# A change to a kernel

A Trainium2 kernel in Tile. Each change is traced through the code before it is run; then its result is given, and at the end why.

## The inputs

From the reference program:

~~~python
D_MODEL = 1024
BATCH = 1
SEQ = 2048
DEPTH = 2
EPS = 1e-6
D_LRU = 384
LRU_HEADS = 6
LRU_HEAD_DIM = D_LRU // LRU_HEADS
CONV_WIDTH = 4
LRU_C = 8.0
MLA_HEADS = 6
QK_NOPE_DIM = 64
QK_ROPE_DIM = 32
V_HEAD_DIM = 64
D_MLA = MLA_HEADS * V_HEAD_DIM
Q_LORA_RANK = 384
KV_LORA_RANK = 256
ROPE_BASE = 10000.0
Q_BLOCK = 128
POOL_WINDOWS = (2, 4, 8, 16)
POOL_GROUP_DIM = 64
D_POOL = POOL_GROUP_DIM * len(POOL_WINDOWS)
D_MIX = D_LRU + D_MLA + D_POOL
IN_SIZES = (D_LRU, D_LRU, Q_LORA_RANK, KV_LORA_RANK, QK_ROPE_DIM, D_MLA, D_POOL, D_POOL)
D_IN = sum(IN_SIZES)
kernel_name = "hybrid_lru_mla_pool_trunk"
_drawn_inputs = setup_inputs
def setup_inputs(seed: int = 0) -> dict:
    key = jax.random.key(seed)
    ks = jax.random.split(key, 20)
    def nrm(k, shape, scale):
        return scale * jax.random.normal(k, shape, jnp.float32)
    u = jax.random.uniform(ks[9], (DEPTH, D_LRU), jnp.float32, minval=0.9, maxval=0.999)
    s = u ** (1.0 / LRU_C)
    lru_lambda = jnp.log(s) - jnp.log1p(-s)
    return {
        "x": nrm(ks[0], (BATCH, SEQ, D_MODEL), 1.0),
        "norm_g": 1.0 + nrm(ks[1], (DEPTH, D_MODEL), 0.02),
        "w_in": nrm(ks[2], (DEPTH, D_MODEL, D_IN), D_MODEL ** -0.5),
        "conv_w": nrm(ks[3], (DEPTH, CONV_WIDTH, D_LRU), CONV_WIDTH ** -0.5),
        "conv_b": nrm(ks[4], (DEPTH, D_LRU), 0.01),
        "w_rg": nrm(ks[5], (DEPTH, LRU_HEADS, LRU_HEAD_DIM, LRU_HEAD_DIM), LRU_HEAD_DIM ** -0.5),
        "b_rg": nrm(ks[6], (DEPTH, D_LRU), 0.01),
        "w_ig": nrm(ks[7], (DEPTH, LRU_HEADS, LRU_HEAD_DIM, LRU_HEAD_DIM), LRU_HEAD_DIM ** -0.5),
        "b_ig": nrm(ks[8], (DEPTH, D_LRU), 0.01),
        "lru_lambda": lru_lambda,
        "q_norm_g": 1.0 + nrm(ks[10], (DEPTH, Q_LORA_RANK), 0.02),
        "w_uq": nrm(ks[11], (DEPTH, Q_LORA_RANK, MLA_HEADS * (QK_NOPE_DIM + QK_ROPE_DIM)), Q_LORA_RANK ** -0.5),
        "kv_norm_g": 1.0 + nrm(ks[12], (DEPTH, KV_LORA_RANK), 0.02),
        "w_ukv": nrm(ks[13], (DEPTH, KV_LORA_RANK, MLA_HEADS * (QK_NOPE_DIM + V_HEAD_DIM)), KV_LORA_RANK ** -0.5),
        "w_pool": nrm(ks[14], (DEPTH, len(POOL_WINDOWS), POOL_GROUP_DIM, POOL_GROUP_DIM), POOL_GROUP_DIM ** -0.5),
        "pool_scale": 1.0 + nrm(ks[15], (DEPTH, D_POOL), 0.1),
        "w_out": nrm(ks[16], (DEPTH, D_MIX, D_MODEL), D_MIX ** -0.5),
        "final_norm_g": 1.0 + nrm(ks[17], (D_MODEL,), 0.02),
    }
def setup_inputs(seed=0):
    import zlib
    import numpy as np
    out = dict(_drawn_inputs(seed))
    spreads = {}
    factors = {'norm_g': 3.911,
     'b_rg': 8.0,
     'b_ig': 8.0,
     'q_norm_g': 8.0,
     'kv_norm_g': 8.0,
     'final_norm_g': 2.876}
    for name, (base, spread) in spreads.items():
        noise = np.random.default_rng([zlib.crc32(name.encode()), seed]).standard_normal(out[name].shape)
        drawn = base * np.exp(spread * noise) if base else spread * noise
        out[name] = __import__('jax').numpy.asarray(drawn.astype(out[name].dtype))
    for name, factor in factors.items():
        out[name] = (out[name] * factor).astype(out[name].dtype)
    return out
~~~

## The kernel

This version passes the check below. Parts that the changes do not touch are left out, as marked.

~~~python
import numpy as np
import concourse.bacc as bacc
import concourse.bass as bass
import concourse.tile as tile
from concourse import mybir
from concourse.bass_utils import run_bass_kernel_spmd
F32 = mybir.dt.float32
F32R = mybir.dt.float32r
F16 = mybir.dt.float16
BF16 = mybir.dt.bfloat16
I32 = mybir.dt.int32
AF = mybir.ActivationFunctionType
ALU = mybir.AluOpType
AX = mybir.AxisListType
PSUM = bass.MemoryType.PSUM
DRAM = bass.MemoryType.DRAM
L = 2
D = 1024
S = 2048
C = 512
NC = S // C
KD = D // 128
EPS = 1e-6
LN64 = float(np.log(64.0))
QK_SCALE = float(96.0 ** -0.5)
NZW = 6
RATES = (6, 5, 5)
WARM = 34
PT = 4
YG = 4
NL = 17
HL = 1
QE = 2
MP = (2, 2, 2, 2)
UL = 3
FINE = 2
BANKS = {"mm": 3, "ax": 2, "sm": 1, "po": 1, "su": 1}
PAR = {}
NPAR = 0
# ... lines 40 to 42 left out
RUNITS = [((p, c), (p, c + 1)) for p in range(3) for c in range(0, NC, 2)]
MAGIC = float(0x5F3759DF)
VH = 129
VW = 6 * VH
QB = 129
def body(nc, tc, a, ctx):
    pool = lambda name, side, **kw: tc.tile_pool(name=name, bufs=1, side=side, reuse_waits="tile", **kw)
    cst = ctx.enter_context(pool("cst", "left"))
    big = ctx.enter_context(pool("big", "left"))
    zwp = ctx.enter_context(pool("zwp", "left"))
    tp = ctx.enter_context(pool("tp", "left"))
    psum = ctx.enter_context(tc.tile_pool(name="psum", bufs=1, space=PSUM))
    dram = ctx.enter_context(tc.tile_pool(name="dram", bufs=1, space=DRAM))
    zwt = [zwp.tile([128, 8 * VW], F16, name=f"zw{i}") for i in range(2)]
    def T(name, dt=F32):
        return tp.tile([128, 512], dt, tag="t", bufs=7, name=name)
    def PS(tag, name):
        return psum.tile([128, 512], F32, tag=tag, bufs=BANKS[tag], name=name)
    def dbg(key, shape):
        if key in a:
            return a[key]
        return dram.tile(shape, F32, name=key)
    idb = cst.tile([128, 128], BF16, name="idb")
    mkk = cst.tile([128, 128], BF16, name="mkk")
    mkq = cst.tile([128, 512], BF16, name="mkq")
    on22 = cst.tile([128, 128], F32R, name="on22")
    ones = on22[:].bitcast(F32)
    idt = cst.tile([128, 128], F32, name="idt")
    junk = cst.tile([128, 512], BF16, name="junk")
    tiny = cst.tile([128, 2], F32, name="tiny")
    nm = cst.tile([128, 32], F16, name="nm")
    gp = cst.tile([128, L, 3, 4], F32, name="gp")
    par = cst.tile([128, NPAR], F32, name="par")
    gs = cst.tile([128, L, KD], F32, name="gs")
    hsc = cst.tile([128, L, 2], F32, name="hsc")
    hinv = cst.tile([128, L], F32, name="hinv")
    gsq = cst.tile([128, L], F32, name="gsq")
    def view(name, *shape):
        o, n = PAR[name]
        v = par[:, o : o + n]
        if len(shape) == 2:
            return v.rearrange("p (a b) -> p a b", a=shape[0])
        if len(shape) == 3:
            return v.rearrange("p (a b c) -> p a b c", a=shape[0], b=shape[1])
        return v
# ... lines 88 to 96 left out
    def masks():
        idf = T("idf")
        nc.sync.dma_start(idf[:, 0:384], a["masks"])
        nc.vector.tensor_copy(idb[:], idf[:, 0:128])
        nc.vector.tensor_copy(mkq[:, 384:512], idf[:, 128:256])
        nc.vector.tensor_copy(mkk[:], idf[:, 256:384])
# ... lines 103 to 128 left out
    def step(item):
        try:
            item[0] = clock[0] + max(1, next(item[1]))
        except StopIteration:
            side.remove(item)
    def spawn(gen):
        item = [clock[0], gen]
        side.append(item)
        step(item)
    def tick():
        clock[0] += 1
        for item in list(side):
            if item[0] <= clock[0]:
                step(item)
    fine = []
    def between():
        if fine and next(fine[0], None) is None:
            fine.pop(0)
    def pow2(ss, out):
        hb = tp.tile([128, 2], I32, tag="p2h", bufs=4, name="hb")
        o = out.bitcast(I32)
        if ss.shape[1] > 1:
            nc.vector.tensor_reduce(out[:, 0:1], ss, AX.X, ALU.add)
            ss = out[:, 0:1]
        nc.vector.tensor_scalar(o[:, 0:1], ss.bitcast(I32), 24, None, ALU.logical_shift_right)
        nc.vector.tensor_scalar(hb[:, 0:1], o[:, 0:1], -1.0, 203.0, ALU.mult, ALU.add)
        nc.vector.tensor_scalar(hb[:, 1:2], o[:, 0:1], 51.0, None, ALU.add)
        nc.vector.tensor_scalar(o, hb[:], 23, None, ALU.logical_shift_left)
    def gains():
        ps = PS("sm", "pp")
        for l in range(L):
            nc.scalar.activation(junk[:, 0:KD], ng[:, l, :], AF.Square, accum_out=gsq[:, l : l + 1])
        nc.tensor.matmul(ps[:, 0:L], ones, gsq[:], start=True, stop=True)
        for l in range(L):
            pow2(ps[:, l : l + 1], hsc[:, l, :])
            nc.vector.tensor_scalar(gs[:, l, :], ng[:, l, :], hsc[:, l, 0:1], 2.0 ** -4, ALU.mult, ALU.mult)
            nc.vector.tensor_scalar(hinv[:, l : l + 1], hsc[:, l, 1:2], 2.0 ** 4, None, ALU.mult)
    def small(name, n=2, dt=F32, bufs=4):
        return cst.tile([128, n], dt, tag=name, bufs=bufs, name=name)
    def prep(srcs, gains, outs, sc, tag="sm", done=None):
        raws = []
        ssq = tp.tile([128, 8], F32, tag="ssq", bufs=4, name="ssq")
        for src in srcs:
            kp, n = src.shape[1], src.shape[2]
            raw = T("raw")
            r = raw[:, 0 : kp * n].rearrange("p (k n) -> p k n", k=kp)
            nc.sync.dma_start(r, src)
            raws.append((raw, r, kp, n))
        yield 1
        for i, (raw, r, kp, n) in enumerate(raws):
            if gains is not None:
                nc.gpsimd.tensor_tensor(r, r, gains[i].unsqueeze(2).broadcast_to([128, kp, n]), ALU.mult)
            nc.scalar.activation(
                junk[:, 0 : kp * n], raw[:, 0 : kp * n], AF.Square, accum_out=ssq[:, i : i + 1]
            )
        yield 1
        ps = PS(tag, "pp")
        n = len(raws)
        nc.tensor.matmul(ps[:, 0:n], ones, ssq[:, 0:n], start=True, stop=True)
        pow2(ps[:, 0:n], sc)
        for (raw, r, kp, n), (hi, lo) in zip(raws, outs):
            nc.scalar.activation(hi, r, AF.Copy, scale=sc[:, 0:1])
            nc.vector.scalar_tensor_tensor(lo, r, sc[:, 0:1], hi, ALU.mult, ALU.subtract)
        if done is not None:
            done()
    def halve(acc, hi, lo):
        nc.scalar.activation(hi, acc, AF.Copy)
        nc.vector.tensor_tensor(lo, acc, hi.bitcast(F32), ALU.subtract)
        return hi, lo
    def colsum(ps, parts):
        for n, x in enumerate(parts):
            nc.tensor.matmul(ps, on22[:], x, start=n == 0, stop=n == 1)
    def rsqrt_compact(psrc, n, post):
        tr = T("tr")
        w = psrc.shape[1]
        nc.vector.transpose(tr[:, 0:w], psrc)
        v = tp.tile([128, w // 32], F32, tag="rv", bufs=3, name="rv")
        y = tp.tile([128, w // 32], F32, tag="ry", bufs=8, name="ry")
        t = tp.tile([128, w // 32], F32, tag="rt", bufs=3, name="rt")
        nc.vector.tensor_scalar(
            v[:], tr[:, 0:w].rearrange("p (b j) -> p b j", j=32)[:, :, 0], 1.0 / n, EPS, ALU.mult, ALU.add
        )
        nc.vector.tensor_scalar(t[:].bitcast(I32), v[:].bitcast(I32), 1, None, ALU.logical_shift_right)
        nc.vector.tensor_scalar(
            y[:].bitcast(I32), t[:].bitcast(I32), -1.0, MAGIC, ALU.mult, ALU.add
        )
        for i in range(3):
            nc.vector.tensor_tensor(t[:], y[:], y[:], ALU.mult)
            nc.vector.scalar_tensor_tensor(t[:], t[:], -0.5, v[:], ALU.mult, ALU.mult)
            nc.vector.scalar_tensor_tensor(y[:], t[:], 1.5, y[:], ALU.add, ALU.mult)
        if post != 1.0:
            nc.vector.tensor_scalar(y[:], y[:], post, None, ALU.mult)
        return y
    def rows(name, n, bufs):
        return tp.tile([128, n], F32, tag=name, bufs=bufs, name=name)
# ... lines 224 to 236 left out
    def spread(y, rb):
        nc.vector.transpose(
            rb.rearrange("p (b j) -> p b j", j=32), y[:].unsqueeze(2).broadcast_to([128, y.shape[1], 32])
        )
    ydr = [dbg(f"y{l}", [KD, 128, S]) for l in range(L)]
    sgd = [dbg(f"sg{l}", [3, 128, S]) for l in range(L)]
    krd = [dram.tile([NC, 32, 2, C], F16, name=f"kr{l}") for l in range(L)]
    wodr = [dram.tile([2, KD, 128, 2, 512], F16, name=f"wo{l}") for l in range(L)]
    xdr = [dbg(f"x{l}", [S, D]) for l in range(L)]
    PASSES = ((0, 0), (0, 1), (1, 0))
    CS = [slice(c * C, (c + 1) * C) for c in range(NC)]
    swap = [(i + 16) % 32 for i in range(32)]
    def piece(c, i):
        r = c * C + 128 * (i // 2)
        return slice(r, r + 128), slice(512 * (i % 2), 512 * (i % 2) + 512)
    def layer_start(l, rinv):
        zt = pool("zt", "right")
        st = {"l": l, "zw": {}, "zt": zt, "zp": zt.__enter__(), "x": a["x"] if l == 0 else xdr[l - 1]}
        hab = [big.tile([128, 2, KD, S // 2], F16, tag=t, name="h" + t) for t in "AB"]
        st["h"] = lambda i, k, c: hab[c // 2][:, i, k, C * (c % 2) : C * (c % 2) + C]
        def LT(name, dt=F32):
            return st["zp"].tile([128, 528], dt, tag="l", bufs=NL, name=name)
        st["LT"] = LT
        def hstage(c, pace, room=None):
            xs = []
            for i in range(8):
                xk = LT("xk")[:, 0:C] if room is None else room[i]
                r, f = piece(c, i)
                nc.sync.dma_start(xk, st["x"][r, f])
                xs.append(xk)
            if pace and room is None:
                yield 1
            if l == 0:
                ss = rows("ss", 8, 2)
                for i, x in enumerate(xs):
                    nc.scalar.activation(junk[:], x, AF.Square, accum_out=ss[:, i : i + 1])
                    if pace and i == 3 and c and room is None:
                        yield 1
                y = rsqrt_rows(ss[:])
            else:
                y = rinv[c]
            for i, x in enumerate(xs):
                w = y[:, i // 2 : i // 2 + 1]
                if i % 2:
                    nc.scalar.activation(x, x, AF.Copy, scale=w)
                else:
                    nc.vector.tensor_scalar(x, x, w, None, ALU.mult)
            for k in range(KD):
                ps = PS(("po", "su")[k % 2], "ht")
                for t in range(4):
                    nc.tensor.transpose(
                        ps[:, 128 * t : 128 * t + 128], xs[2 * t + k // 4][:, 128 * (k % 4) : 128 * (k % 4) + 128], idt[:]
                    )
                hi, lo, g = st["h"](0, k, c), st["h"](1, k, c), gs[:, l, k : k + 1]
                nc.scalar.activation(hi, ps[:], AF.Copy, scale=g)
                nc.vector.scalar_tensor_tensor(lo, ps[:], g, hi, ALU.mult, ALU.subtract)
                if pace and k % 2:
                    yield 1
        st["hstage"] = hstage
        return st
    ZSETS = ((0, 3, 15, 16, 17), (1, 4, 11, 13), (2, 5, 12, 14), (6, 7), (8, 9, 10))
    ZORDER = tuple(m for z in ZSETS for m in z)
    def zweight(st, m, tag="sm"):
        l = st["l"]
        x = ZORDER.index(m) % NZW
        w = zwt[x // 3][:, 2048 * (x % 3) : 2048 * (x % 3) + 2048].rearrange("p (i k n) -> p i k n", i=2, k=KD)
        sc = small("zsc", 4, bufs=16)
        st["zw"][m] = (w, sc)
        def done():
            nc.vector.tensor_tensor(sc[:, 2:3], sc[:, 1:2], hinv[:, l : l + 1], ALU.mult)
            nc.vector.tensor_scalar(sc[:, 3:4], sc[:, 2:3], 0.5, None, ALU.mult)
        ks = (slice(0, 4), slice(4, 8))
        return prep(
            [a["win"][l, m, :, k, :] for k in ks],
            None,
            [(w[:, 0, k, :], w[:, 1, k, :]) for k in ks],
            sc[:, 0:2],
            done=done,
            tag=tag,
        )
    zbank = [0]
    def zgroup(st, m, c, few):
        w, sc = st["zw"][m]
        zbank[0] += 1
        ps = PS("mm" if few else ("mm", "mm", "po", "mm", "su")[zbank[0] % 5], "zps")
        n = 0
        for k in range(KD):
            for i, j in PASSES:
                nc.tensor.matmul(
                    ps[:], w[:, i, k, :], st["h"](j, k, c), start=n == 0, stop=n == 3 * KD - 1
                )
                n += 1
            if k % FINE == FINE - 1:
                between()
        return ps, sc
    def layer(st):
        l = st["l"]
        last = l + 1 == L
        LT = st["LT"]
        mlq = pool("mlq", "left")
        mq = mlq.__enter__()
        mlk = pool("mlk", "left")
        mp = mlk.__enter__()
        lsa = mq.tile([128, 11, 528], F32, tag="cqh", name="lsa")
        lsb = mp.tile([128, 7, 528], F32, tag="ckh", name="lsb")
        ssy = cst.tile([128, NC, KD], F32, tag="ssy", bufs=2, name="ssy")
        def emit_y(y, k, c):
            nc.sync.dma_start(ydr[l][k, :, CS[c]], y)
            nc.scalar.activation(junk[:], y, AF.Square, accum_out=ssy[:, c, k : k + 1])
        groups = []
        for z in ZSETS:
            groups += [(m, c) for c in range(NC) for m in z]
            if z == (6, 7):
                groups.append(("kr", 0))
        uses = {m: [g for g, (n, _) in enumerate(groups) if n == m] for m in ZORDER}
        begin = {}
        for p in range(len(ZORDER)):
            m = ZORDER[p]
            if m in st["zw"]:
                continue
            free = uses[ZORDER[p - NZW]][-1] + 1 if p >= NZW else 0
            begin.setdefault(max(free, uses[m][0] - 6), []).append(m)
        gws = []
        def lru_weights():
            for j in range(3):
                gr = T("gr")
                g3 = gr[:, 0:256].rearrange("p (g m) -> p g m", g=2)
                nc.sync.dma_start(g3, a["wg"][l, j])
                gw = mq.tile([128, 2, 2, 128], F32R, tag="wq", bufs=3, name="gw")
                nc.scalar.activation(gw[:, 0], g3, AF.Copy)
                nc.vector.tensor_tensor(gw[:, 1], g3, gw[:, 0].bitcast(F32), ALU.subtract)
                gws.append(gw)
        def parted(x):
            xs = LT("xa", F32R)[:, 0:C], LT("xb", F32R)[:, 0:C]
            for t, h, o in ((xs[0], slice(0, 64), slice(64, 128)), (xs[1], slice(64, 128), slice(0, 64))):
                nc.scalar.activation(t[h], x[h], AF.Copy)
                nc.vector.tensor_tensor(t[o], x[h], t[h].bitcast(F32), ALU.subtract)
            return xs
        halo = cst.tile([128, 3, 4], F32, tag="halo", bufs=1, name="halo")
        nc.vector.memset(halo[:], 0.0)
        def scratch(c, n):
            x = 6 * (c % 2) + n
            return lsa[:, x, 0:C] if x < 11 else lsb[:, x - 11, 0:C]
# ... lines 380 to 407 left out
        def lru_out(j, c, ps, sc):
            sg = scratch(c, 5)
            nc.scalar.activation(sg, ps[:], AF.Tanh, scale=sc[:, 3:4])
            nc.vector.scalar_tensor_tensor(sg, sg, 1.0, ps[:], ALU.add, ALU.mult)
            yield YG + 1
            tr, ti, tt, hsn = (scratch(c, n) for n in (1, 2, 3, 4))
            nc.vector.scalar_tensor_tensor(ti, tr, 0.5, ti, ALU.mult, ALU.mult)
            nc.vector.tensor_tensor_scan(hsn, tt, ti, halo[:, j, 3:4], ALU.mult, ALU.add)
            nc.vector.tensor_copy(halo[:, j, 3:4], hsn[:, C - 1 : C])
            nc.vector.scalar_tensor_tensor(sg, sg, sc[:, 3:4], hsn, ALU.mult, ALU.mult)
            emit_y(sg, j, c)
        pws = {}
        H = 15
        def pool_weights(j):
            gr = T("gr")
            nc.sync.dma_start(gr[:, 0:128], a["wp"][l, j])
            pw = LT("pw", F32R)[:, 0:256].rearrange("p (i m) -> p i m", i=2)
            nc.scalar.activation(pw[:, 0], gr[:, 0:128], AF.Copy)
            nc.vector.tensor_tensor(pw[:, 1], gr[:, 0:128], pw[:, 0].bitcast(F32), ALU.subtract)
            prev = tp.tile([128, 16], F32, tag="phalo", bufs=2, name="prev")
            nc.vector.memset(prev[:], 0.0)
            pws[j] = (pw, prev)
        pg_ = {}
        def pool_in(j, c, ps, sc):
# ... lines 432 to 456 left out
            pg = PS("ax", "pg")
            for n, (i, q) in enumerate(PASSES):
                nc.tensor.matmul(pg[:], pw[:, i, :], (xh, xl)[q][:, 0:C], start=n == 0, stop=n == 2)
            sg, yf, done = pg_[j, c]
            nc.vector.scalar_tensor_tensor(sg, sg, yf[:, 0:1], pg[:], ALU.mult, ALU.mult)
            emit_y(sg, 6 + j, c)
        def pool_gate(j, c, ps, sc):
            sg = LT("sg")[:, 0:C]
            nc.scalar.activation(sg, ps[:], AF.Tanh, scale=sc[:, 3:4])
            nc.vector.scalar_tensor_tensor(sg, sg, 1.0, ps[:], ALU.add, ALU.mult)
            yf = small("yf", 1, bufs=4)
            nc.vector.tensor_tensor(yf[:], sc[:, 3:4], pscl[:, l, j : j + 1], ALU.mult)
            pg_[j, c] = (sg, yf, None)
            return
            yield
        hats = {}
        lat = {}
        def latent(kind, i, c, ps, sc):
            n = 2 if kind == "k" else 3
            if kind not in hats:
                nm = "ckh" if kind == "k" else "cqh"
                hats[kind] = (mp if kind == "k" else mq).tile([128, 2, n, S], F16, tag=nm, name=nm)
            hat = hats[kind]
            raw = LT("raw")[:, 0:C]
            nc.scalar.activation(raw, ps[:], AF.Copy, scale=sc[:, 2:3])
            if i == 0:
                lat[kind, c] = ([], LT("acc")[:, 0:C])
                nc.scalar.activation(lat[kind, c][1], raw, AF.Square)
            else:
                sq = LT("sq")[:, 0:C]
                nc.scalar.activation(sq, raw, AF.Square)
                nc.vector.tensor_tensor(lat[kind, c][1], lat[kind, c][1], sq, ALU.add)
            raws, acc = lat[kind, c]
            raws.append(raw)
            if i < n - 1:
                return
            parts = halve(acc, LT("sqh", F32R)[:, 0:C], LT("sql", F32R)[:, 0:C])
            yield 2
            pn = PS("sm", "pn")
            colsum(pn[:], parts)
            y = rsqrt_compact(pn[:], 128 * n, 512.0)
            rb = acc
            spread(y, rb)
            for i, r in enumerate(raws):
                nc.vector.tensor_tensor(r, r, rb, ALU.mult)
                nc.scalar.activation(hat[:, 0, i, CS[c]], r, AF.Copy)
                nc.vector.tensor_tensor(hat[:, 1, i, CS[c]], r, hat[:, 0, i, CS[c]], ALU.subtract)
                yield 1
            lat[kind, c] = "done"
        wr = mp.tile([128, 2, KD, 32], F16, tag="wr", name="wr")
        krt = mp.tile([128, 2, 512], F16, tag="krt", name="krt")
        def krope():
            ps = PS("ax", "krp")
            n = 0
            for k in range(KD):
                for i, j in PASSES:
                    for c in range(NC):
                        nc.tensor.matmul(
                            ps[32 * c : 32 * c + 32, :],
                            wr[:, i, k, :],
                            st["h"](j, k, c),
                            start=n == 0,
                            stop=n == 3 * KD - 1,
                            tile_position=(0, 32 * c),
                        )
                    n += 1
            kr, ksw = LT("kr")[:, 0:C], LT("ksw")[:, 0:C]
            ct, sn = LT("ct")[:, 0:C], LT("sn")[:, 0:C]
            nc.sync.dma_start(ct, a["cosk"])
            nc.sync.dma_start(sn, a["sink"])
            nc.scalar.activation(kr, ps[:], AF.Copy, scale=sig[:, 3:4])
            nc.vector.stream_shuffle(ksw, kr, mask=swap)
            nc.gpsimd.tensor_tensor(kr, kr, ct, ALU.mult)
            nc.gpsimd.tensor_tensor(ksw, ksw, sn, ALU.mult)
            nc.vector.tensor_tensor(kr, kr, ksw, ALU.add)
            nc.scalar.activation(krt[:, 0, :], kr, AF.Copy)
            nc.vector.tensor_tensor(krt[:, 1, :], kr, krt[:, 0, :], ALU.subtract)
            nc.sync.dma_start(krd[l].rearrange("c r i x -> (c r) i x"), krt[:])
        wk = mp.tile([128, 2, 2, 384], F16, name="wk")
        wv = mp.tile([128, 2, 2, 384], F16, name="wv")
        wq = []
        ksc, vsc, qsc, rsc = (small(n, 2, bufs=2) for n in ("ksc", "vsc", "qsc", "rsc"))
        sig = small("sig", 6, bufs=2)
        gbf = small("gbf", 3, bufs=2)
        def key_weights():
            yield from prep(
                [a["wukv"][l, :, i : i + 1, 0:384] for i in range(2)],
                [kg[:, l, i : i + 1] for i in range(2)],
                [(wk[:, 0, i : i + 1, :], wk[:, 1, i : i + 1, :]) for i in range(2)],
                ksc[:],
            )
            yield 1
            yield from prep([a["wkr"][l]], None, [(wr[:, 0], wr[:, 1])], rsc[:])
            nc.vector.tensor_scalar(rsc[:, 0:1], rsc[:, 0:1], hsc[:, l, 0:1], 2.0 ** -14, ALU.mult, ALU.mult)
            nc.vector.tensor_scalar(rsc[:, 1:2], rsc[:, 1:2], hsc[:, l, 1:2], 2.0 ** 14, ALU.mult, ALU.mult)
            nc.vector.tensor_scalar(sig[:, 0:1], ksc[:, 0:1], 0.25, None, ALU.mult)
            nc.vector.scalar_tensor_tensor(sig[:, 0:1], rsc[:, 0:1], 0.125, sig[:, 0:1], ALU.mult, ALU.min)
            nc.vector.tensor_scalar(sig[:, 1:2], ksc[:, 1:2], 4.0, None, ALU.mult)
            nc.vector.scalar_tensor_tensor(sig[:, 1:2], rsc[:, 1:2], 8.0, sig[:, 1:2], ALU.mult, ALU.max)
            nc.vector.scalar_tensor_tensor(sig[:, 2:3], ksc[:, 1:2], 2.0 ** -9, sig[:, 0:1], ALU.mult, ALU.mult)
            nc.vector.scalar_tensor_tensor(sig[:, 3:4], rsc[:, 1:2], 2.0 ** -10, sig[:, 0:1], ALU.mult, ALU.mult)
        def value_weights():
            yield from prep(
                [a["wukv"][l, :, i : i + 1, 384:768] for i in range(2)],
                [kg[:, l, i : i + 1] for i in range(2)],
                [(wv[:, 0, i : i + 1, :], wv[:, 1, i : i + 1, :]) for i in range(2)],
                vsc[:],
            )
            nc.vector.tensor_scalar(gbf[:], gbf[:], 4.0, vsc[:, 1:2], ALU.mult, ALU.mult)
        def query_weights():
            ks = (slice(0, 2), slice(2, 3))
            for _ in range(3):
                wq.append(mq.tile([128, 2, 3, 192], F16, tag="wq", bufs=3, name="wq"))
            yield from prep(
                [a["wuq"][l, p, :, k, :] for p in range(3) for k in ks],
                [qg[:, l, k] for p in range(3) for k in ks],
                [(wq[p][:, 0, k, :], wq[p][:, 1, k, :]) for p in range(3) for k in ks],
                qsc[:],
            )
            nc.vector.scalar_tensor_tensor(
                sig[:, 4:5], qsc[:, 1:2], 16.0 * QK_SCALE, sig[:, 1:2], ALU.mult, ALU.mult
            )
        def attn_gate(j, c, ps, sc):
            sg = LT("sg")[:, 0:C]
            nc.scalar.activation(sg, ps[:], AF.Tanh, scale=sc[:, 3:4])
            nc.vector.scalar_tensor_tensor(sg, sg, 1.0, ps[:], ALU.add, ALU.mult)
            nc.sync.dma_start(sgd[l][j, :, CS[c]], sg)
            if c == 0:
                nc.vector.tensor_copy(gbf[:, j : j + 1], sc[:, 3:4])
            return
            yield
        kq = []
        def head_tiles(p, where, tag):
            t = where.tile([128, 2, 4, S], F16, tag=tag, name=f"kq{p}")
            kq.append(t)
            nc.gpsimd.memset(t[96:97, :, 0, :], 32768.0)
            for h in range(2):
                for i in range(2):
                    nc.sync.dma_start(
                        t[64:96, h, i, :].rearrange("r (c x) -> r c x", c=NC), krd[l][:, :, i, :].rearrange("c r x -> r c x")
                    )
        def split64(p, i, c, ps, scale):
            t = tp.tile([128, 2, 512], F16, tag="t", bufs=7, name="pq")
            nc.scalar.activation(t[:, 0, :], ps[:], AF.Copy, scale=scale)
            nc.vector.scalar_tensor_tensor(t[:, 1, :], ps[:], scale, t[:, 0, :], ALU.mult, ALU.subtract)
            for h in range(2):
                nc.sync.dma_start(kq[p][0:64, h, i : i + 2, CS[c]], t[64 * h : 64 * h + 64, :, :])
        def keys(p, c, tag):
            ps = PS(tag, "kps")
            for n in range(6):
                k, (i, j) = n // 3, PASSES[n % 3]
                nc.tensor.matmul(
                    ps[:], wk[:, i, k, 128 * p : 128 * p + 128], hats["k"][:, j, k, CS[c]], start=n == 0, stop=n == 5
                )
            split64(p, 0, c, ps, sig[:, 2:3])
        vt = [t[:].rearrange("p (t h x) -> p t h x", t=8, h=6) for t in zwt]
        def values_of(t, tag):
            ps = PS(tag, "vps")
            for n in range(6):
                k, (i, j) = n // 3, PASSES[n % 3]
                nc.tensor.matmul(
                    ps[:, 0:384], hats["k"][:, j, k, 128 * t : 128 * t + 128], wv[:, i, k, :],
                    start=n == 0, stop=n == 5,
                )
            v = vt[t // 8][:, t % 8]
            p3 = ps[:, 0:384].rearrange("p (h x) -> p h x", h=6)
            if t % 8 == 0:
                nc.gpsimd.memset(vt[t // 8][:, :, :, 128:129], 1.0)
            nc.scalar.activation(v[:, :, 64:128], p3, AF.Copy, scale=2.0 ** -11)
            nc.vector.scalar_tensor_tensor(
                v[:, :, 0:64], p3, 2.0 ** -11, v[:, :, 64:128], ALU.mult, ALU.subtract
            )
        def query(p, c, tag):
            ps = PS(tag, "qps")
            for n in range(9):
                k, (i, j) = n // 3, PASSES[n % 3]
                nc.tensor.matmul(
                    ps[:], wq[p][:, i, k, 0:128], hats["q"][:, j, k, CS[c]], start=n == 0, stop=n == 8
                )
            split64(p, 2, c, ps, 2.0 ** -13)
        def q_rope(x, tag):
            units = RUNITS[x]
            ps = PS(tag, "qrp")
            ct, sn, qs = T("ct"), T("sn"), T("qsw")
            nc.sync.dma_start(ct[:], a["rq"][x, 0])
            nc.sync.dma_start(sn[:], a["rq"][x, 1])
            for n in range(9):
                k, (i, j) = n // 3, PASSES[n % 3]
                for u, (p, c) in enumerate(units):
                    nc.tensor.matmul(
                        ps[64 * u : 64 * u + 64, :],
                        wq[p][:, i, k, 128:192],
                        hats["q"][:, j, k, CS[c]],
                        start=n == 0,
                        stop=n == 8,
                        tile_position=(0, 64 * u),
                    )
            nc.vector.stream_shuffle(qs[:], ps[:], mask=swap)
            nc.vector.scalar_tensor_tensor(ct[:], ps[:], 2.0 ** -13, ct[:], ALU.mult, ALU.mult)
            nc.vector.scalar_tensor_tensor(sn[:], qs[:], 2.0 ** -13, sn[:], ALU.mult, ALU.mult)
            nc.vector.tensor_tensor(ct[:], ct[:], sn[:], ALU.add)
            t = tp.tile([128, 2, 512], F16, tag="t", bufs=7, name="pr")
            nc.scalar.activation(t[:, 0, :], ct[:], AF.Copy)
            nc.vector.tensor_tensor(t[:, 1, :], ct[:], t[:, 0, :], ALU.subtract)
            for g, (p, c, h) in enumerate([(p, c, h) for p, c in units for h in range(2)]):
                nc.sync.dma_start(kq[p][64:96, h, 2:4, CS[c]], t[32 * g : 32 * g + 32, :, :])
        def row_max(qc, p, per):
            t = kq[p]
            mx = tp.tile([128, 8, 4], F32, tag="mx", bufs=1, name="mx")
            segs = [(h, j, s) for h in range(2) for j in range(4) for s in range(qc + 1)]
            for x, (h, j, s) in enumerate(segs):
                q0 = qc * C + 128 * j
                n = C if s < qc else 128 * (j + 1)
                pm = PS("ax", "pm")
                nc.tensor.matmul(
                    pm[:, 0:n], t[0:96, h, 2, q0 : q0 + 128], t[0:96, h, 0, s * C : s * C + n], start=True, stop=True
                )
                m = mx[:, 4 * h + j, s : s + 1]
                if s < qc:
                    nc.vector.tensor_reduce(m, pm[:], AX.X, ALU.max)
                else:
                    nc.vector.tensor_tensor_reduce(
                        out=pm[:, 0:n], in0=pm[:, 0:n], in1=mkq[:, C - n : C], op0=ALU.add, op1=ALU.max,
                        scale=1.0, scalar=-3.0e38, accum_out=m,
                    )
                if x % per == per - 1 and x < len(segs) - 1:
                    yield 1
            if qc:
                m8 = tp.tile([128, 8], F32, tag="m8", bufs=1, name="m8")
                nc.vector.tensor_reduce(m8[:], mx[:, :, 0 : qc + 1], AX.X, ALU.max)
                src = m8[:]
            else:
                src = mx[:, :, 0]
            nc.vector.tensor_scalar(nm[:, 0:8], src, -(2.0 ** -15), None, ALU.mult)
            nt = tp.tile([128, 32], F16, tag="nt", bufs=2, name="nt")
            nc.vector.transpose(nt[:], nm[:])
            nd = dram.tile([128, 32], F16, name=f"nm{l}_{qc}_{p}")
            nc.sync.dma_start(nd[:], nt[:])
            rows = nd[:].rearrange("(g r) x -> r g x", g=4)
            for h in range(2):
                nc.sync.dma_start(
                    t[96:97, h, 2, CS[qc]].rearrange("o (j g x) -> o j g x", j=4, g=4),
                    rows[4 * h : 4 * h + 4].unsqueeze(0),
                )
        units = [(qc, p) for qc in range(NC) for p in range(3)]
        maxed = set()
        def maxima(us, per):
            for u in us:
                while (u[1], u[0] // 2) not in have:
                    yield 1
                if u not in maxed:
                    yield from row_max(*u, per[u[0]])
                    maxed.add(u)
        def early():
            for t in range(6):
                values_of(t, "ax")
                yield 1
            head_tiles(0, big, "A")
            for c in range(NC):
                keys(0, c, "ax")
                yield 1
            for c in range(2):
                while lat.get(("q", c)) != "done":
                    yield 1
                query(0, c, "ax")
                yield 1
            q_rope(0, "ax")
            yield 1
            for qc in range(2):
                yield from row_max(qc, 0, 3)
                maxed.add((qc, 0))
        wosc = small("wosc", 2, bufs=2)
        def out_prep():
            pieces = [(f, k) for k in range(KD) for f in range(2)]
            ssq = rows("sso", 16, 1)
            def load(f, k):
                raw = T("raw")
                nc.sync.dma_start(raw[:], a["wout"][l, k][:, 512 * f : 512 * f + 512])
                return raw
            for x in range(0, 16, 2):
                raws = [load(*fk) for fk in pieces[x : x + 2]]
                yield 1
                for i, raw in enumerate(raws):
                    nc.scalar.activation(junk[:], raw[:], AF.Square, accum_out=ssq[:, x + i : x + i + 1])
                yield 1
            ps = PS("sm", "pp")
            nc.tensor.matmul(ps[:, 0:16], ones, ssq[:], start=True, stop=True)
            pow2(ps[:, 0:16], wosc[:])
            for x in range(0, 16, 2):
                raws = [load(*fk) for fk in pieces[x : x + 2]]
                yield 1
                for (f, k), raw in zip(pieces[x : x + 2], raws):
                    w = tp.tile([128, 2, 512], F16, tag="t", bufs=7, name="wp")
                    nc.scalar.activation(w[:, 0], raw[:], AF.Copy, scale=wosc[:, 0:1])
                    nc.vector.scalar_tensor_tensor(
                        w[:, 1], raw[:], wosc[:, 0:1], w[:, 0], ALU.mult, ALU.subtract
                    )
                    nc.sync.dma_start(wodr[l][f, k], w[:])
                yield 2
        lru_weights()
        g1, g2, g3 = (NC * sum(len(z) for z in ZSETS[:n]) for n in (1, 2, 3))
        events = {
            g1 - 3: [lambda: pool_weights(0)],
            g2 - 3: [lambda: pool_weights(1)],
            18: [lambda: spawn(out_prep())],
            g2 + 4: [lambda: spawn(key_weights())],
            g3 + 2: [lambda: spawn(value_weights())],
            g3 + 9: [lambda: spawn(query_weights())],
            g3 + 10: [lambda: fine.append(early())],
        }
        for g, (m, c) in enumerate(groups):
            if g < g1 and (g == 0 or (g + HL) % len(ZSETS[0]) == 0):
                nxt = (g + HL) // len(ZSETS[0]) + (1 if l == 0 else 2)
                if nxt < NC:
                    early_room = [lsb[:, 3 + n, 0:C] for n in range(4)] + [lsa[:, (7 + n) % 11, 0:C] for n in range(10)]
                    spawn(st["hstage"](nxt, True, early_room if l == 0 and nxt == 1 else None))
            for ev in events.get(g, ()):
                ev()
            for w in begin.get(g, ()):
                spawn(zweight(st, w))
            if m == "kr":
                krope()
                tick()
                continue
            ps, sc = zgroup(st, m, c, g < g1)
            if m < 3:
                spawn(lru_in(m, c, ps, sc))
            elif m < 6:
                spawn(lru_out(m - 3, c, ps, sc))
            elif m < 8:
                spawn(latent("k", m - 6, c, ps, sc))
            elif m < 11:
                spawn(latent("q", m - 8, c, ps, sc))
            elif m < 13:
                spawn(pool_in(m - 11, c, ps, sc))
            elif m < 15:
                spawn(pool_gate(m - 13, c, ps, sc))
            else:
                spawn(attn_gate(m - 15, c, ps, sc))
            tick()
        while side:
            tick()
        st["zt"].__exit__(None, None, None)
        kqr = pool("kqr", "right")
        kqp = kqr.__enter__()
        head_tiles(1, big, "B")
        turn = [0]
        def bank():
            turn[0] += 1
            return ("mm", "po", "mm", "su", "sm")[turn[0] % 5]
        head_tiles(2, kqp, "C")
        have = {(0, 0)}
        rest = []
        for p in (1, 2):
            for n in range(5):
                rest += [lambda p=p, n=n: keys(p, n, bank())] if n < NC else []
                rest += [lambda t=5 * p + n + 1: values_of(t, bank())]
            if p < QE:
                rest += [lambda p=p: query(p, 0, bank()), lambda p=p: query(p, 1, bank())]
                rest += [lambda p=p: q_rope(2 * p, bank()), lambda p=p: have.add((p, 0))]
        spawn(maxima(units, MP))
        for f in rest:
            f()
# ... lines 820 to 825 left out
        def out_weights():
            for f in range(2):
                for k in range(KD):
                    w = ap_[0].tile([128, 2, 512], F16, tag="wo", bufs=16, name="wo")
                    nc.sync.dma_start(w[:], wodr[l][f, k])
                    wo[f, k] = w
                    if k % 2:
                        yield 1
        ready = {}
        def finish(qc, p, acc):
# ... lines 836 to 839 left out
            r = tp.tile([128, 4, 2], F32, tag="rv", bufs=3, name="r")
# ... lines 841 to 860 left out
        def scores(qc, p, kb, acc):
# ... lines 862 to 867 left out
            pw_ = pp.tile([128, 2, 512], F32, tag="p32", bufs=3, name="p32")
            ph = pw_[:].bitcast(BF16).rearrange("p h (n e) -> p h n e", e=2)[:, :, :, 1]
            pl = pp.tile([128, 2, 512], F16, tag="pl", bufs=2, name="pl")
# ... lines 871 to 880 left out
            def values():
# ... lines 882 to 895 left out
                if end:
                    spawn(finish(qc, p, acc))
            return values
        rinv = [None] * NC
        hurry = []
        def outproj(c, rate, tags, yb, keep=None):
# ... lines 902 to 919 left out
            if keep is not None:
                yield from outproj_last(c, rate, yb, f, *keep())
                return
            ss = rows("os", 8, 2)
# ... lines 924 to 940 left out
        def out_product(ps, yb, n, m):
            k, (i, j) = m // 3, PASSES[m % 3]
            nc.tensor.matmul(
                ps[:], yb[:, j, k, 128 * (n // 2) : 128 * (n // 2) + 128], wo[n % 2, k][:, i, :],
                start=m == 0, stop=m == 3 * KD - 1,
            )
# ... lines 947 to 972 left out
        def final(c):
            for f in range(2):
                g = T("g")
                nc.sync.dma_start(g[:], a["fgb"][:, 512 * f : 512 * f + 512])
                for t in range(4):
                    xk = T("xk")
                    r, h = piece(c, 2 * t + f)
                    nc.sync.dma_start(xk[:], xdr[l][r, h])
                    yield 1 if c == NC - 2 else 3
                    nc.vector.scalar_tensor_tensor(xk[:], xk[:], rinv[c][:, t : t + 1], g[:], ALU.mult, ALU.mult)
                    nc.sync.dma_start(a["out"][r, h], xk[:])
        xsrc = st["x"]
        fp_ = []
        def keep():
            xf = fp_[0].tile([128, 8, 512], F32, tag="x", bufs=1, name="xf")
            return xf, fp_[0].tile([128, D], F32, tag="g", bufs=1, name="fgb")
        def out_stream():
            for c in range(NC - 1):
                while ready.get(c, 0) < 3:
                    yield 1
                yb = ap_[0].tile([128, 2, KD, C], F16, tag="yb", bufs=1, name="yb")
                yield from outproj(c, RATES[c], ("sm",), yb)
                if last:
                    yield 1
                    spawn(final(c))
        def later_queries():
            for p, x in ((2, 0), (0, 1), (1, 1), (2, 1))[QE - 2 :]:
                for c in range(2 * x, 2 * x + 2):
                    query(p, c, ("sm", "mm")[c % 2])
                    yield 1
                q_rope(2 * p + x, "sm")
                have.add((p, x))
                yield 1
        lq = later_queries()
        spawn(lq)
        queue = []
        for u, (qc, p) in enumerate(units):
# ... lines 1010 to 1014 left out
            if u == UL:
# ... lines 1016 to 1019 left out
                ap_.append(att.__enter__())
                spawn(out_weights())
                spawn(out_stream())
            for kb in range(nk):
                queue.append(scores(qc, p, kb, acc))
# ... lines 1025 to 1032 left out
        yb3 = big.tile([128, 2, KD, C], F16, tag="B", name="yb3")
# ... lines 1034 to 1036 left out
        if last:
            fin = pool("fin", "right")
            fp_.append(fin.__enter__())
        spawn(pre)
        for _ in range(PT):
            tick()
# ... lines 1043 to 1046 left out
        if not last:
# ... lines 1048 to 1050 left out
            def starts():
                yield 2
                yield from nst["hstage"](0, True)
                yield from nst["hstage"](1, True)
            def weights(ms):
                for m in ms:
                    yield from zweight(nst, m, "ax")
            spawn(starts())
            spawn(weights(ZORDER[:NZW]))
            while side:
                tick()
# ... lines 1062 to 1068 left out
    nc.sync.dma_start(idt[:], a["masks"][:, 0:128])
    gains()
    warm = PS("su", "warm")
    for _ in range(WARM):
        nc.tensor.matmul(warm[:], mkq[:, 0:128], mkq[:], start=True, stop=True)
    st = layer_start(0, None)
    first = [zweight(st, m) for m in ZORDER[:NZW]]
    spawn(st["hstage"](0, True))
    spawn(first[0])
    tick()
    tick()
    tick()
    for g in first[1:]:
        spawn(g)
        tick()
    gate_params(st["LT"]("sp"))
    masks()
    while side:
        tick()
    for l in range(L):
        st = layer(st)
def arrange(x, norm_g, w_in, conv_w, conv_b, w_rg, b_rg, w_ig, b_ig, lru_lambda,
            q_norm_g, w_uq, kv_norm_g, w_ukv, w_pool, pool_scale, w_out, final_norm_g):
    f = np.float32
    A = lambda v: np.ascontiguousarray(np.asarray(v))
# ... lines 1094 to 1098 left out
    ins["win"] = A(np.stack([wk_[:, :, :, s : s + 128] for s in starts], axis=1))
    ins["wkr"] = A(wk_[:, :, :, 1408:1440])
    par["ng"] = A(np.asarray(norm_g).reshape(L, KD, 128).transpose(2, 0, 1))
    prm = np.zeros((128, L, 3, 8), f)
# ... lines 1103 to 1143 left out
    two = lambda t, c: np.tile(t[:, C * c : C * c + C], (2, 1))
# ... lines 1145 to 1158 left out
def launch(nc, ins, outs):
    from contextlib import ExitStack
    a = {}
    for k, v in ins.items():
        a[k] = nc.dram_tensor(k, v.shape, F32, kind="ExternalInput").ap()
    for k, s in outs.items():
        a[k] = nc.dram_tensor(k, s, F32, kind="ExternalOutput").ap()
    with tile.TileContext(nc) as tc, ExitStack() as ctx:
        body(nc, tc, a, ctx)
    if not nc.is_finalized():
        nc.finalize()
def kernel(**arrays):
    ins = arrange(**arrays)
    nc = bacc.Bacc("TRN2", target_bir_lowering=False, num_devices=1)
    launch(nc, ins, {"out": [S, D]})
    r = run_bass_kernel_spmd(nc, [ins], core_ids=[0])
    return np.ascontiguousarray(r.results[0]["out"])[None]
~~~

## The check

Each version is built for the chip and then run in the instruction-level simulator with its race detector on. The run must end, and the outputs must be finite and agree with the reference within bounds. A version can fail by a data race, a semaphore race, a deadlock, NaN or inf, wrong values, a read of memory that it has not written, or a refusal by the build. The simulator fills memory that was never written with NaN and refuses most reads of bytes that still belong to an earlier tile. Tile gives a tile its slot at its first write; tiles of one tag take their slots in the order in which the code first writes them, while other ready work may be reordered; a deadlock over slots is found when the kernel is built.

## Change 1, to the kernel above

~~~diff
--- before.py
+++ after.py
@@ -165,7 +165,7 @@
             nc.vector.tensor_scalar(hinv[:, l : l + 1], hsc[:, l, 1:2], 2.0 ** 4, None, ALU.mult)
     def small(name, n=2, dt=F32, bufs=4):
         return cst.tile([128, n], dt, tag=name, bufs=bufs, name=name)
-    def prep(srcs, gains, outs, sc, tag="sm", done=None):
+    def prep(srcs, gains, outs, sc, tag="sm", done=None, late=1):
         raws = []
         ssq = tp.tile([128, 8], F32, tag="ssq", bufs=4, name="ssq")
         for src in srcs:
@@ -181,7 +181,7 @@
             nc.scalar.activation(
                 junk[:, 0 : kp * n], raw[:, 0 : kp * n], AF.Square, accum_out=ssq[:, i : i + 1]
             )
-        yield 1
+        yield late
         ps = PS(tag, "pp")
         n = len(raws)
         nc.tensor.matmul(ps[:, 0:n], ones, ssq[:, 0:n], start=True, stop=True)
@@ -296,7 +296,7 @@
         return st
     ZSETS = ((0, 3, 15, 16, 17), (1, 4, 11, 13), (2, 5, 12, 14), (6, 7), (8, 9, 10))
     ZORDER = tuple(m for z in ZSETS for m in z)
-    def zweight(st, m, tag="sm"):
+    def zweight(st, m, tag="sm", late=1):
         l = st["l"]
         x = ZORDER.index(m) % NZW
         w = zwt[x // 3][:, 2048 * (x % 3) : 2048 * (x % 3) + 2048].rearrange("p (i k n) -> p i k n", i=2, k=KD)
@@ -313,6 +313,7 @@
             sc[:, 0:2],
             done=done,
             tag=tag,
+            late=late,
         )
     zbank = [0]
     def zgroup(st, m, c, few):
@@ -491,7 +492,7 @@
             if i < n - 1:
                 return
             parts = halve(acc, LT("sqh", F32R)[:, 0:C], LT("sql", F32R)[:, 0:C])
-            yield 2
+            yield 3
             pn = PS("sm", "pn")
             colsum(pn[:], parts)
             y = rsqrt_compact(pn[:], 128 * n, 512.0)
@@ -544,9 +545,10 @@
                 [kg[:, l, i : i + 1] for i in range(2)],
                 [(wk[:, 0, i : i + 1, :], wk[:, 1, i : i + 1, :]) for i in range(2)],
                 ksc[:],
+                late=2,
             )
             yield 1
-            yield from prep([a["wkr"][l]], None, [(wr[:, 0], wr[:, 1])], rsc[:])
+            yield from prep([a["wkr"][l]], None, [(wr[:, 0], wr[:, 1])], rsc[:], late=2)
             nc.vector.tensor_scalar(rsc[:, 0:1], rsc[:, 0:1], hsc[:, l, 0:1], 2.0 ** -14, ALU.mult, ALU.mult)
             nc.vector.tensor_scalar(rsc[:, 1:2], rsc[:, 1:2], hsc[:, l, 1:2], 2.0 ** 14, ALU.mult, ALU.mult)
             nc.vector.tensor_scalar(sig[:, 0:1], ksc[:, 0:1], 0.25, None, ALU.mult)
@@ -561,6 +563,7 @@
                 [kg[:, l, i : i + 1] for i in range(2)],
                 [(wv[:, 0, i : i + 1, :], wv[:, 1, i : i + 1, :]) for i in range(2)],
                 vsc[:],
+                late=2,
             )
             nc.vector.tensor_scalar(gbf[:], gbf[:], 4.0, vsc[:, 1:2], ALU.mult, ALU.mult)
         def query_weights():
@@ -572,6 +575,7 @@
                 [qg[:, l, k] for p in range(3) for k in ks],
                 [(wq[p][:, 0, k, :], wq[p][:, 1, k, :]) for p in range(3) for k in ks],
                 qsc[:],
+                late=2,
             )
             nc.vector.scalar_tensor_tensor(
                 sig[:, 4:5], qsc[:, 1:2], 16.0 * QK_SCALE, sig[:, 1:2], ALU.mult, ALU.mult
@@ -711,6 +715,7 @@
             for t in range(6):
                 values_of(t, "ax")
                 yield 1
+                yield 1
             head_tiles(0, big, "A")
             for c in range(NC):
                 keys(0, c, "ax")
@@ -773,7 +778,7 @@
             for ev in events.get(g, ()):
                 ev()
             for w in begin.get(g, ()):
-                spawn(zweight(st, w))
+                spawn(zweight(st, w, late=2))
             if m == "kr":
                 krope()
                 tick()
~~~

### Trace

1. The hunks, in order.
   - `prep` gains `late=1`, and its second yield becomes `yield late`. It touches tag "t" (raw tiles), "ssq", and the PSUM tag given by `tag`.
   - `zweight` gains `late` and forwards it, in two hunks. This touches the `zwt` thirds and `sc`.
   - `latent` yields 3 instead of 2 between `halve` and `PS("sm", "pn")`. This moves the hat writes and `lat[kind, c] = "done"`.
   - `key_weights` (both preps), `value_weights` and `query_weights` pass `late=2`. This moves the writes of wk, wr, wv, wq and the scales.
   - `early` gains a second `yield 1` after each of six `values_of`.
   - The main loop spawns `zweight(st, w, late=2)`.
   No shape, engine or operand changes. Only the order in which instructions are emitted moves.

2. Group numbers. ZSETS have 5, 4, 4, 2 and 3 members, with NC = 4. The groups are 0–19, 20–35, 36–51, 52–59, then "kr" at 60, then 61–72. So g2 = 36 and g3 = 52. Before group g runs, the clock (relative to layer start) is g, and the tick after it makes it g+1. A spawn at g with yield n resumes when the clock reaches g+n.

3. Do the z weights still arrive before their first `zgroup`? A spawn at group b loads, squares at clock b+1, and with `late=2` writes w and sc at b+3, which is the tick after group b+2.
   - p=6 (m=4): free = 15+1 = 16, first use 21, written after 18.
   - p=11 (m=12): slot of p=5, last used at 32, so begin 33, written after 35, first use 38.
   - p=12: begin 34, first use 39.
   - p=17 (m=10): begin max(51, 57) = 57, written after 59, first use 63.
   Every case has margin. `max(free, uses[m][0] - 6)` closes it, and the slot overwrite stays after the earlier owner's last use.

4. Do the other weights arrive in time?
   - `key_weights` starts at 40: first prep writes at clock 43, second loads at 44, squares at 45, writes wr and sig at 47. `krope` is at 60.
   - `value_weights` starts at 54: wv at clock 57. The first `values_of` is inside group 62.
   - `query_weights` starts at 61: six raws loaded, squares at 62, wq at 64. The first `query` waits on `lat`, which is later still (step 6).
   No read precedes its write here.

5. Do the hats of "k" exist when `early` reads them? Chunk 3 ends at group 59: pn is emitted at clock 62 with half 0, half 1 at 63, the tick after group 62. `values_of` for t = 0..5 reads columns 0–767, chunks 0 and 1, long since written. `keys(0, 3)` must come after group 62; step 7 places it in group 65. That question closes.

6. When does `lat["q", c]` become "done"? For c=0 the third member is group 63, so with `yield 3` pn comes at clock 66. Three `yield 1` follow, so "done" is at 69, the tick after group 68. For c=1 it is group 66, so pn at 69 and "done" at 72, the tick after group 71. Before the change these were after 67 and after 70.

7. How far does `early` get? It is appended at g3+10 = 62 and stepped only by `between()`, which `zgroup` calls when `k % FINE == FINE - 1`: 4 calls per group. Groups 62–72 are 11 groups, 44 calls.
   - Calls 1–12: six `values_of`, two calls each.
   - Calls 13–16 (group 65): `head_tiles`, then keys 0–3.
   - Calls 17–28: waiting for ("q", 0). Call 29 (group 69): `query(0, 0)`.
   - Calls 30–40: waiting for ("q", 1). Call 41 (group 72): `query(0, 1)`.
   - Call 42: `q_rope(0)`.
   - Call 43: `row_max(0, 0, 3)` segments 0–2. Call 44: segments 3–5.
   Then the calls run out. `row_max(0, 0)` has 8 segments, so 6 and 7, the `nm` write and `maxed.add((0, 0))` are still pending.

8. Same count for the old code: values at calls 1–6, keys 7–10, queries at 25 and 37, `q_rope` 38, `row_max(0, 0)` over calls 39–41. So (0, 0) was in `maxed` by call 41, and `row_max(1, 0)` was left with calls 45 and 46. The passing code therefore also ended the loop with `fine` nonempty. The leftover must be run somewhere not printed; lines 820–825, after `for f in rest`, are left out, and no guess is made at them. No drain is printed before `spawn(maxima(units, MP))`: `while side: tick()` steps only `side`, and `head_tiles` does not call `between`.

9. What does `spawn(maxima(units, MP))` do now? `spawn` steps at once. The first unit is (0, 0), `have = {(0, 0)}` lets it through, and `if u not in maxed` holds in the changed version. So a second `row_max(0, 0, 2)` starts while the first is suspended. In the old code the test was false, and the generator stopped waiting for (1, 0) in `have`.

10. Slots for that second call. `mx = tp.tile([128, 8, 4], F32, tag="mx", bufs=1, ...)`: one slot, owned by the first call's mx, still to be written by segments 6 and 7 and read by the `tensor_scalar` into nm. The second call emits segments 0 and 1 (per = 2): two `PS("ax", "pm")` tiles, each matmul followed by `tensor_tensor_reduce` with `accum_out=m` in the new mx. That accumulator write needs the mx slot. "ax" has BANKS 2, so after earlier users drain both banks are held by these two pm tiles until their reduces run.

11. Can the first call finish ahead of them? Its segments 6 and 7 need new "ax" tiles, and these are written later in code order than the two pm tiles of the second call. Tiles of one tag take slots in that order, so reordering other work does not help. The cycle is: new mx waits for the old mx; the old mx waits for pm of segment 6; that waits for an "ax" bank; the bank waits for a reduce into the new mx. `rest` uses only mm, po, su and sm, so it neither breaks nor needs the cycle. If the unseen lines drain `fine` after `rest`, the cycle is exactly this; if they never drained it, the old mx would keep its only slot anyway.

12. Remaining places: raw tiles live longer in tag "t" (7 slots). `query_weights` holds six from group 61 until clock 64. Is a `tr` emitted in that window stuck? At clock 62 the "k" chunk 3 `pn`/`tr` is emitted with six raws pending on a later "sm" tile. The z raws of m=10 (begin 57) are finished at 60, and `out_prep`'s tiles need no later "sm" bank. One slot remains for `tr`, so this closes, though with no spare.

13. Weighing: weights and hats arrive in time, and operands are unchanged. The delay of "done" plus six extra yields pushes `maxed.add((0, 0))` past the last `between()`, so two `row_max(0, 0)` interleave over one mx slot and two ax banks. The forecast is a slot deadlock found when the kernel is built; the unseen drain is the remaining uncertainty.

Verdict before the run: it deadlocks (chance of passing: 7 in 100).

### Result

The version deadlocked.

~~~text
DeadlockException: Deadlock detected!
Tile mx_4534 (needed by I-4537, InstCustomDveAnt from kernel.py::682) is waiting for a slot of tag 'mx' (without tag= or offset=, a tile's tag is its name) of pool 'tp' (bufs=1); all of that tag's slots are held by mx_4447.
Tile pm_4553 (needed by I-4554, InstMatmult from kernel.py::675) is waiting for a slot of tag 'ax' of pool 'psum' (bufs=2); all of that tag's slots are held by pm_4535, pm_4538.
Tile qps_5062 (needed by I-5063, InstMatmult from kernel.py::637) is waiting for a slot of tag 'sm' of pool 'psum' (bufs=1); all of that tag's slots are held by qrp_4985.
If the tiles on a line above must be live at the same time, raise bufs= for their tag or give some of them another tag.
  line 1178, in kernel: launch(nc, ins, {"out": [S, D]})
  line 1171, in launch: with tile.TileContext(nc) as tc, ExitStack() as ctx:
~~~

## Trying a fix

Steps 7 to 11 found it: `mx_4447` is the suspended `row_max(0, 0)`; `mx_4534`, `pm_4535` and `pm_4538` belong to its duplicate. Steps 6 and 7 leave `yield 3` alone decisive: the waits absorb the six extra yields. Restoring `yield 2` fills `maxed` before `spawn(maxima(units, MP))`.

~~~diff
--- before.py
+++ after.py
@@ -493,5 +493,5 @@
                 return
             parts = halve(acc, LT("sqh", F32R)[:, 0:C], LT("sql", F32R)[:, 0:C])
-            yield 3
+            yield 2
             pn = PS("sm", "pn")
             colsum(pn[:], parts)
~~~

The queries return to calls 25 and 37, `q_rope` to 38, and `row_max(0, 0)` finishes in call 41 of 44, so `maxima` skips it and no second `mx` is taken. The six extra yields only end the keys at call 16, before call 25. The later weight writes stay. The last "k" `tr` now comes at clock 61, before the six query raws. Some risk remains in how the longer-lived raws interleave over the seven "t" slots. Chance of passing: 92 in 100.

The patched version passed the check.

The run confirms that the six extra yields and every `late=2` can stay beside `yield 2`; it tests none of them alone, and the patched version was not run on a chip. The patch cures the fault for the check. It gives up the longer wait in `latent`. As in the kernel that passed, `row_max(1, 0)` is still suspended after call 44, so the patch too rests on the left-out lines that resume it before `maxima` starts another unit. To skip a unit already started elsewhere, `maxima` still tests only `maxed`, which is filled at a unit's end. A separate mark set when a unit starts, not run, would keep `maxima` from starting the same unit twice, but not from interleaving another unit over the one `mx` slot.

## Why change 1 failed

The rule that decides the case is printed under "The check": tiles of one tag are first written in the order in which the code writes them. With `bufs=1` on "mx", a second `row_max` cannot write its tile until the last emitted use of the first one's tile, and work behind it in the "ax" order cannot pass it. Before the change these lines were protected only by the count: (0, 0) was in `maxed` by call 41 of 44.

On a chip. The build stops while the instructions are being ordered, so no program exists and nothing reaches a chip.

The trace in hindsight. The forecast was right, and steps 7 to 11 decided it. Step 13 is false in "plus six extra yields pushes": the patched version keeps those yields and passes, since values end at call 12, keys at 16, and the queries stay at 25 and 37. By the same count `yield 3` alone, not run, puts the queries at 29 and 41 and leaves (0, 0) open after call 44.

Step 11's last clause is false too. A tile's release waits only for the accesses that the code emits, so a first call that was never resumed would have freed the old `mx` after segment 5's reduce. The cycle needs segments 6 and 7 to be emitted later. The counts of steps 6 to 8 hold.

Steps 8 and 11 lean on left-out lines for the drain. The close ids in the message suggest that row maxima were likely stepped among `rest`, not after it; step 11 left that as an "If".

To carry over. When a yield is lengthened ahead of a generator stepped a fixed number of times, count those steps to the line that marks its work done, and check whether another generator, with the same work or other work, can need the same one-slot tag while the first still has uses of its tile to emit.
